# A change to a kernel

A Trainium2 kernel in Tile for eight cores. Each change is traced through the code before it is run; then its result is given, and at the end why.

## The inputs

From the reference program:

~~~python
D_MODEL = 1024
BATCH = 1
SEQ = 1024
DEPTH = 2
N_MIXERS = 2
N_LAYERS_A = (DEPTH + N_MIXERS - 1) // N_MIXERS
N_LAYERS_B = DEPTH // N_MIXERS
LRU_WIDTH = D_MODEL
LRU_HEADS = 4
LRU_HEAD_DIM = LRU_WIDTH // LRU_HEADS
CONV_WIDTH = 4
LRU_C = 8.0
MIN_RAD = 0.9
MAX_RAD = 0.999
POOL_WINDOWS = (2, 4, 8, 16)
POOL_GROUPS = len(POOL_WINDOWS)
POOL_GROUP_DIM = D_MODEL // POOL_GROUPS
D_FF = 4 * D_MODEL
N_MOD = 6
EPS = 1e-6
kernel_name = "hybrid_rglru_multiscale_pool_adaln"
_drawn_inputs = setup_float32
def setup_float32(seed: int = 0) -> dict:
    key = jax.random.key(0)
    ks = jax.random.split(key, 26)
    f32 = jnp.float32
    nrm = lambda k, shape, s: (jax.random.normal(k, shape, f32) * s)
    d, w, hd, na, nb = D_MODEL, LRU_WIDTH, LRU_HEAD_DIM, N_LAYERS_A, N_LAYERS_B
    rad = jnp.sqrt(jax.random.uniform(ks[15], (na, w), f32, MIN_RAD ** 2, MAX_RAD ** 2))
    return {
        "x": nrm(ks[0], (BATCH, SEQ, d), 1.0),
        "c": nrm(ks[1], (BATCH, d), 1.0),
        "w_mod": nrm(ks[2], (DEPTH, d, N_MOD * d), 0.5 * d ** -0.5),
        "b_mod": nrm(ks[3], (DEPTH, N_MOD * d), 0.02),
        "norm_mix_g": 1.0 + nrm(ks[4], (DEPTH, d), 0.05),
        "norm_ffn_g": 1.0 + nrm(ks[5], (DEPTH, d), 0.05),
        "lru_w_y": nrm(ks[6], (na, d, w), d ** -0.5),
        "lru_b_y": nrm(ks[7], (na, w), 0.02),
        "lru_w_in": nrm(ks[8], (na, d, w), d ** -0.5),
        "lru_b_in": nrm(ks[9], (na, w), 0.02),
        "lru_conv_w": nrm(ks[10], (na, CONV_WIDTH, w), CONV_WIDTH ** -0.5),
        "lru_conv_b": nrm(ks[11], (na, w), 0.02),
        "lru_w_a": nrm(ks[12], (na, LRU_HEADS, hd, hd), hd ** -0.5),
        "lru_b_a": nrm(ks[13], (na, LRU_HEADS, hd), 0.02),
        "lru_w_x": nrm(ks[14], (na, LRU_HEADS, hd, hd), hd ** -0.5),
        "lru_b_x": nrm(ks[16], (na, LRU_HEADS, hd), 0.02),
        "lru_lambda": jnp.log(rad) - jnp.log1p(-rad),
        "lru_w_out": nrm(ks[17], (na, w, d), w ** -0.5),
        "lru_b_out": nrm(ks[18], (na, d), 0.02),
        "pool_w": nrm(ks[19], (nb, POOL_GROUPS, POOL_GROUP_DIM, POOL_GROUP_DIM), POOL_GROUP_DIM ** -0.5),
        "pool_scale": 1.0 + nrm(ks[20], (nb, d), 0.1),
        "ffn_w1": nrm(ks[21], (DEPTH, d, D_FF), d ** -0.5),
        "ffn_w2": nrm(ks[22], (DEPTH, D_FF, d), D_FF ** -0.5),
        "final_norm_g": 1.0 + nrm(ks[23], (d,), 0.05),
    }
def setup_float32(seed=0):
    import zlib
    import numpy as np
    out = dict(_drawn_inputs(seed))
    spreads = {}
    factors = {'norm_mix_g': 3.223,
     'lru_b_y': 8.0,
     'lru_b_in': 5.359,
     'lru_conv_b': 5.288,
     'lru_b_a': 8.0,
     'lru_b_x': 8.0,
     'lru_b_out': 8.0,
     'norm_ffn_g': 3.31,
     'pool_scale': 3.232}
    for name, (base, spread) in spreads.items():
        noise = np.random.default_rng([zlib.crc32(name.encode()), seed]).standard_normal(out[name].shape)
        drawn = base * np.exp(spread * noise) if base else spread * noise
        out[name] = __import__('jax').numpy.asarray(drawn.astype(out[name].dtype))
    for name, factor in factors.items():
        out[name] = (out[name] * factor).astype(out[name].dtype)
    return out
def setup_inputs():
    return {k: jnp.asarray(v).astype(jnp.bfloat16) for k, v in setup_float32(0).items()}
~~~

## The kernel

This version passes the check below. Parts that the changes do not touch are left out, as marked.

~~~python
import numpy as np
import ml_dtypes
from concourse import mybir
import concourse.bass as bass
from concourse.libnrt import get_dma_mask_from_physical, logical_to_physical_core_id, PhysicalAddress
F32 = mybir.dt.float32
BF = mybir.dt.bfloat16
ALU = mybir.AluOpType
ACT = mybir.ActivationFunctionType
EPS = 1e-6
WINS = (2, 4, 8, 16)
def input_shard_spec():
    h = "hbm"
    return {
        "lru_w_y": (None, None, h), "lru_w_in": (None, None, h),
        "lru_b_y": (None, h), "lru_b_in": (None, h),
        "lru_conv_w": (None, None, h), "lru_conv_b": (None, h),
        "lru_w_a": (None, h, None, None), "lru_w_x": (None, h, None, None),
        "lru_b_a": (None, h, None), "lru_b_x": (None, h, None),
        "lru_lambda": (None, h), "lru_w_out": (None, h, None),
        "ffn_w1": (None, None, h), "ffn_w2": (None, h, None),
    }
# ... lines 23 to 48 left out
def kernel(tc, ins, outs):
    nc = tc.nc
    out = outs[0]
    POOL = mybir.EngineType.Pool
    EO = {POOL, mybir.EngineType.PE, mybir.EngineType.Activation, mybir.EngineType.DVE}
# ... lines 54 to 61 left out
    with es:
# ... lines 63 to 68 left out
        V, S, G, PE = nc.vector, nc.scalar, nc.gpsimd, nc.tensor
        def mm(name="mm"):
            return pp.tile([128, 512], F32, name=name, tag="mm")
        def sm(name="sm"):
            return ps.tile([128, 512], F32, name=name, tag="sm")
        def T(shape, dt, name, tag=None):
            return cp.tile(shape, dt, name=name, tag=tag or name)
        SYNC = mybir.DependencyInfo(mybir.DependencyClass.Sync, mybir.DependencyReason.DATA)
        issued = []
        pace = [4]
        def load(dst, src):
            i = nc.sync.dma_start(out=dst, in_=src)
            if len(issued) >= pace[0]:
                tc.add_manual_dep(i.ins, issued[-pace[0]], SYNC, reason="load pacing")
            issued.append(i.ins.name)
            return i
        def load_split(dst, src, n):
            k = dst.shape[1] // n
            for i in range(n):
                load(dst[:, i * k:(i + 1) * k], src[:, i * k:(i + 1) * k])
# ... lines 89 to 95 left out
        G.affine_select(out=idf[:], in_=idf[:], compare_op=ALU.not_equal, fill=1.0, base=0,
                        pattern=[[-1, 128]], channel_multiplier=1)
        dum = T([128, 1], F32, "dum")
        V.memset(dum[:], 1.0)
        ones = T([128, 128], BF, "ones")
        V.memset(ones[:], 1.0)
        def table(func):
            S.activation(dum[:], dum[:], func)
        lamr = T([4, 128], BF, "lamr")
        S.dma_start(out=lamr[:], in_=ins["lru_lambda"].rearrange("l (t p) -> (l t) p", p=128))
        crow = T([8, 128], BF, "crow")
        nc.sync.dma_start(out=crow[:], in_=ins["c"][0, :].rearrange("(t p) -> t p", p=128))
        wm1 = T([128, 8, 256], BF, "wm1")
        wmv = ins["w_mod"].rearrange("l (k p) e -> l p k e", p=128)
        for i in range(2):
            load(wm1[:, 4 * i:4 * i + 4, :], wmv[0, :, 4 * i:4 * i + 4, bass.ds(pid * 256, 256)])
        xtt = T([128, 2, 1024], BF, "xtt")
        xt = [xtt[:, i] for i in range(2)]
        xh = T([4, 1024], BF, "xh")
        gbase = (gpid // 2) * 256
        for i in range(2):
            G.dma_start(out=xt[i], in_=ins["x"][0, bass.ds(gbase + i * 128, 128), :])
        G.dma_start(out=xh[:], in_=ins["x"][0, bass.ds((gbase + 1020) % 1024, 4), :])
        bm1 = T([1, 256], BF, "bm1")
        nc.sync.dma_start(out=bm1[:], in_=ins["b_mod"][0:1, bass.ds(pid * 256, 256)])
        cst = T([128, 32], F32, "cst")
        nc.sync.dma_start(out=cst[:], in_=cst_d[bass.ds(pid, 1), :, :].rearrange("r p c -> (r p) c"))
        prmA = T([40, 128], BF, "prmA")
        prmB = T([44, 128], BF, "prmB")
        def rows_load(tile, srcs):
            a = 0
            for n, src in srcs:
                G.dma_start(out=tile[a:a + n, :], in_=src)
                a += n
        wyin = T([128, 2, 8, 512], BF, "wyin", tag="ev")
# ... lines 131 to 138 left out
        wmm = wp.tile([128, 8, 1280], BF, name="wmm", tag="wff")
# ... lines 140 to 149 left out
        def load_w1(l):
            w1[l] = wp.tile([128, 8, 2048], BF, name=f"w1_{l}", tag="wff")
            v = ins["ffn_w1"][l].rearrange("(k p) f -> p k f", p=128)
            for hf in range(2):
                for i in range(8):
                    if l == 1 and hf == 0 and i == 1:
                        pace[0] = 4
                    load(w1[l][:, i, hf * 1024:(hf + 1) * 1024], v[:, i, hf * 1024:(hf + 1) * 1024])
        def load_w2(l):
            w2[l] = wp.tile([128, 16, 1024], BF, name=f"w2_{l}", tag="wff")
            load_split(w2[l], ins["ffn_w2"][l].rearrange("(k p) f -> p k f", p=128), 16)
# ... lines 161 to 165 left out
        idb = T([128, 128], BF, "idb")
        V.tensor_copy(idb[:], idf[:])
        wps0 = [None]
        def warm(n):
            w_ = sm("warm")
            for i in range(n):
                PE.matmul(w_[:, 0:128], lhsT=ones[:], rhs=ones[:], start=True, stop=True)
        with tc.collective(replica_groups=[list(range(8))],
                           shared_outs=[rows1[:], rows2[:], pfx[:], qr_m[:]],
                           sems=5) as cc0:
            cc = cc0
            sems = list(cc.sems)
            rows_load(prmA, (
                (16, ins["norm_mix_g"].rearrange("l (t p) -> (l t) p", p=128)),
                (4, ins["lru_b_in"].rearrange("l (t p) -> (l t) p", p=128)),
                (16, ins["lru_conv_w"].rearrange("l k (t p) -> (l k t) p", p=128)),
                (4, ins["lru_conv_b"].rearrange("l (t p) -> (l t) p", p=128)),
            ))
            epst = T([128, 1], F32, "epst")
            V.memset(epst[:], EPS)
            table(ACT.Tanh)
            cth = T([8, 128], F32, "cth")
# ... lines 188 to 190 left out
            V.scalar_tensor_tensor(out=cs[:], in0=cth[:], scalar=1.0, in1=crow[:], op0=ALU.add, op1=ALU.mult)
            V.scalar_tensor_tensor(out=la[:], in0=lamr[:], scalar=-1.0, in1=lamr[:], op0=ALU.mult, op1=ALU.max)
            le = T([4, 128], F32, "le")
            S.activation(le[:], la[:], ACT.Exp, scale=-1.0)
            ll = T([4, 128], F32, "ll")
            S.activation(ll[:], le[:], ACT.Ln, bias=1.0)
            table(ACT.Sqrt)
            cps = sm("cps")
            PE.transpose(cps[:, 0:8], cs[:], idf[0:8, 0:8])
            condT = T([128, 8], BF, "condT")
            V.tensor_scalar(condT[:], cps[:, 0:8], 0.5, None, ALU.mult)
            m1ps = sm("m1ps")
            for k in range(8):
                PE.matmul(m1ps[0:1, 0:256], lhsT=condT[:, k:k + 1], rhs=wm1[:, k, :], start=k == 0, stop=k == 7)
            lm = T([4, 128], F32, "lm")
            V.tensor_scalar(lm[:], lamr[:], 0.0, None, ALU.min)
            lw = T([4, 128], F32, "lw")
            V.tensor_scalar(lw[:], le[:], 1.0, 1.0, ALU.add, ALU.subtract)
            lz = T([4, 128], F32, "lz")
            V.tensor_scalar(lz[:], lw[:], 0.0, None, ALU.is_equal)
            V.tensor_tensor(lw[:], lw[:], lz[:], ALU.add)
            ss = [T([128, 1], F32, f"ss{i}") for i in range(3)]
            rs = [T([128, 1], F32, f"rs{i}") for i in range(3)]
            junk0 = T([128, 1024], BF, "junk0", tag="gl")
            junk1 = T([128, 1024], BF, "junk1", tag="xc")
            mrow = T([1, 256], F32, "mrow")
            V.tensor_tensor(mrow[:], m1ps[0:1, 0:256], bm1[:], ALU.add)
# ... lines 218 to 224 left out
                (8, ins["lru_b_out"].rearrange("l (t p) -> (l t) p", p=128)),
                (8, ins["pool_scale"].rearrange("l (t p) -> (l t) p", p=128)),
            ))
            S.activation(junk0[:], xt[0], ACT.Square, accum_out=ss[0][:])
            V.scalar_tensor_tensor(out=junk1[:], in0=xt[1], scalar=1.0, in1=xt[1], op0=ALU.mult, op1=ALU.mult, accum_out=ss[1][:])
            S.activation(rs[0][:], ss[0][:], ACT.Sqrt, scale=1.0 / 1024, bias=epst[:])
            S.activation(rs[1][:], ss[1][:], ACT.Sqrt, scale=1.0 / 1024, bias=epst[:])
            S.activation(junk0[0:4, :], xh[:], ACT.Square, accum_out=ss[2][0:4, :])
            S.activation(rs[2][0:4, :], ss[2][0:4, :], ACT.Sqrt, scale=1.0 / 1024, bias=epst[0:4, :])
            table(ACT.Exp)
            xn = [T([128, 1024], BF, "xn0"), T([128, 1024], BF, "xn1"), T([4, 1024], BF, "xn2")]
            for i, (src, np_) in enumerate(((xt[0], 128), (xt[1], 128), (xh[:], 4))):
                V.reciprocal(rs[i][:np_], rs[i][:np_])
                V.tensor_scalar(xn[i][:], src, rs[i][:np_], None, ALU.mult)
            xTb = T([128, 8, 256], BF, "xTb")
            rts = [mm("rt") for _ in range(2)]
            for i in range(2):
                for d in range(8):
                    rtb = rts[d // 4][:].bitcast(BF).rearrange("p (a c) -> p a c", a=4)
                    PE.transpose(rtb[:, d % 4, i * 128:(i + 1) * 128], xt[i][:, d * 128:(d + 1) * 128], idb[:])
            for b in range(2):
                S.copy(xTb[:, 4 * b:4 * b + 4, :], rts[b][:].bitcast(BF).rearrange("p (a c) -> p a c", a=4))
            hts = [mm("ht") for _ in range(2)]
            htb = [h_[:].bitcast(BF).rearrange("p (a c) -> p a c", a=4) for h_ in hts]
            def ht_tr(i):
                for d in (0, 4, 1, 5, 2, 6, 3, 7):
                    PE.transpose(htb[d // 4][:, d % 4, i * 128:(i + 1) * 128], xn[i][:, d * 128:(d + 1) * 128], idb[:])
            ht_tr(0)
            ppa = mm("ppa")
            PE.transpose(ppa[:].bitcast(BF)[:, 0:40], prmA[:], idb[0:40, 0:40])
            PA = T([128, 40], F32, "PA")
            V.tensor_copy(PA[:], ppa[:].bitcast(BF)[:, 0:40])
            ht_tr(1)
            htx = mm("htx")
            hxb = htx[:].bitcast(BF)[:, 0:32].rearrange("p (d c) -> p d c", c=4)
            for d in range(8):
                PE.transpose(hxb[:, d, :], xn[2][:, d * 128:(d + 1) * 128], idb[0:4, 0:4])
            dg = T([128, 16, 128], BF, "dg")
            def diag(q):
                V.tensor_scalar(dg[:, q, :], idb[:], PA[:, 20 + q:21 + q], None, ALU.mult)
            mtp = sm("mtp")
            PE.transpose(mtp[:, 0:8], rows1[:, 0:128], idf[0:8, 0:8])
            PE.transpose(mtp[:, 8:16], rows1[:, 128:256], idf[0:8, 0:8])
            warm(14)
            mt1 = T([128, 16], F32, "mt1")
            V.tensor_copy(mt1[:].rearrange("p (r a) -> p r a", a=2), mtp[:, 0:16].rearrange("p (a r) -> p r a", a=2))
            A0 = T([128, 8], F32, "A0")
            V.scalar_tensor_tensor(out=A0[:], in0=mt1[:, 8:16], scalar=1.0, in1=PA[:, 0:8], op0=ALU.add, op1=ALU.mult)
            hT = T([128, 8, 260], BF, "hT")
            hx = T([128, 8, 4], F32, "hx")
            V.tensor_tensor(hx[:], hxb, A0[:].unsqueeze(2).broadcast_to([128, 8, 4]), ALU.mult)
            V.tensor_tensor(hT[:, :, 0:4], hx[:], mt1[:, 0:8].unsqueeze(2).broadcast_to([128, 8, 4]), ALU.add)
            for d in range(4):
                V.tensor_scalar(hT[:, d, 4:260], htb[0][:, d, :], A0[:, d:d + 1], mt1[:, d:d + 1], ALU.mult, ALU.add)
                e = d + 4
                S.activation(hT[:, e, 4:260], htb[1][:, d, :], ACT.Identity, bias=mt1[:, e:e + 1], scale=A0[:, e:e + 1])
            for q in range(16):
                diag(q)
            V.reciprocal(lw[:], lw[:])
            V.tensor_tensor(ll[:], ll[:], lz[:], ALU.add)
            V.tensor_tensor(lw[:], lw[:], le[:], ALU.mult)
            V.tensor_tensor(ll[:], ll[:], lw[:], ALU.mult)
            V.tensor_tensor(ll[:], lm[:], ll[:], ALU.subtract)
            xr = T([128, 4, 260], BF, "xr")
            for fp in range(2):
                xp = [mm("xin") for _ in range(2)]
                for ki, k in enumerate((0, 4, 1, 5, 2, 6, 3, 7)):
                    for a in range(2):
                        f = 2 * fp + a
                        PE.matmul(xp[a][:, 0:260], lhsT=win[:, k, f * 128:(f + 1) * 128], rhs=hT[:, k, :], start=ki == 0, stop=ki == 7)
                f = 2 * fp
                S.activation(xr[:, f, :], xp[0][:, 0:260], ACT.Identity, bias=PA[:, 16 + f:17 + f])
                V.tensor_scalar(xr[:, f + 1, :], xp[1][:, 0:260], PA[:, 17 + f:18 + f], None, ALU.add)
                G.tensor_scalar(xr[:, f:f + 2, 0:4], xr[:, f:f + 2, 0:4], cst[:, 24:25], None, ALU.mult)
            ygp = []
            def wy_mm(f):
                p_ = mm("yg")
                for k in range(8):
                    PE.matmul(p_[:, 0:256], lhsT=wy[:, k, f * 128:(f + 1) * 128], rhs=hT[:, k, 4:260], start=k == 0, stop=k == 7)
                ygp.append(p_)
            ppb = sm("ppb")
            PE.transpose(ppb[:].bitcast(BF)[:, 0:44], prmB[:], idb[0:44, 0:44])
            PB = T([128, 44], F32, "PB")
# ... lines 308 to 315 left out
            def conv(f):
                p_ = sm("cv")
                for k in range(4):
                    PE.matmul(p_[:, 0:256], lhsT=dg[:, k * 4 + f, :], rhs=xr[:, f, 1 + k:257 + k], start=k == 0, stop=k == 3)
                if f % 2:
                    V.tensor_scalar(xc[:, f, :], p_[:, 0:256], PA[:, 36 + f:37 + f], None, ALU.add)
                else:
                    S.activation(xc[:, f, :], p_[:, 0:256], ACT.Identity, bias=PA[:, 36 + f:37 + f])
            thr = T([128, 4, 256], F32, "thr")
            thi = T([128, 4, 256], F32, "thi")
            thsum = T([128, 4], F32, "thsum")
            av = thr
            tl = T([128, 4, 256], F32, "tl")
            uu = thi
            snd = T([128, 8], F32, "snd")
            def gate(f):
                hh, jt = f // 2, f % 2
                p_ = mm("gate")
                for g, w in enumerate((wa, wx)):
                    for it in range(2):
                        PE.matmul(p_[:, g * 256:g * 256 + 256], lhsT=w[:, 2 * hh + it, jt * 128:(jt + 1) * 128],
                                  rhs=xc[:, 2 * hh + it, :], start=it == 0, stop=it == 1)
                S.activation(thr[:, f, :], p_[:, 0:256], ACT.Tanh, bias=bah[:, f:f + 1], scale=0.5, accum_out=thsum[:, f:f + 1])
                S.activation(thi[:, f, :], p_[:, 256:512], ACT.Tanh, bias=bah[:, 4 + f:5 + f], scale=0.5)
                V.tensor_scalar(thr[:, f, :], thr[:, f, :], 1.0, k2[:, f:f + 1], ALU.add, ALU.mult)
                V.scalar_tensor_tensor(out=uu[:, f, :], in0=thi[:, f, :], scalar=1.0, in1=xc[:, f, :], op0=ALU.add, op1=ALU.mult)
            def head(hh):
                hs_ = slice(2 * hh, 2 * hh + 2)
                S.activation(tl[:, hs_, :], thr[:, hs_, :], ACT.Tanh, scale=-0.5)
                S.activation(av[:, hs_, :], thr[:, hs_, :], ACT.Exp)
            def head_u(hh):
                hs_ = slice(2 * hh, 2 * hh + 2)
                V.scalar_tensor_tensor(out=uu[:, hs_, :], in0=av[:, hs_, :], scalar=1.0, in1=uu[:, hs_, :], op0=ALU.add, op1=ALU.mult)
            for f in range(3):
                conv(f)
            gate(0)
            conv(3)
            gate(1)
            wy_mm(0)
            head(0)
            gate(2)
            gate(3)
            head(1)
            ts_ = T([128, 4], F32, "ts_")
            V.scalar_tensor_tensor(out=ts_[:], in0=thsum[:], scalar=256.0, in1=k2[:], op0=ALU.add, op1=ALU.mult)
            S.activation(snd[:, 0:4], ts_[:], ACT.Exp)
            head_u(0)
            for f in range(1, 4):
                wy_mm(f)
            def mod_mm(q0, n):
                mp = sm("mp")
                for q in range(n):
                    for k in range(8):
                        PE.matmul(mp[:, q:q + 1], lhsT=wmm[:, k, (q0 + q) * 128:(q0 + q + 1) * 128], rhs=condT[:, k:k + 1], start=k == 0, stop=k == 7)
                return mp
            def mod_rows(q0, n, bias, rows, sem, mp):
                if q0 == 0:
                    ms = T([128, n], F32, f"ms{q0}")
                    V.tensor_copy(ms[:], mp[:, 0:n])
                else:
                    ms = mp
                mt = sm("mt")
                PE.transpose(mt[0:n, 0:128], ms[:], idf[:])
                mr = T([n, 128], F32, f"mr{q0}")
                V.tensor_tensor(mr[:], mt[0:n, 0:128], bias[:], ALU.add)
                inc = cc.remote_dma_broadcast_einops(rows[:], mr[:], remote_sem=sem, repeat="R q p -> S (R q) p")
                cc.wait_inc(sem, inc, acquire=[rows[:]])
            for hh in range(2):
                S.activation(tl[:, 2 * hh:2 * hh + 2, :], tl[:, 2 * hh:2 * hh + 2, :], ACT.Sqrt)
            mod_rows(0, 4, bm2, rows2, sems[2], mod_mm(0, 4))
            warm(46)
            head_u(1)
            G.tensor_tensor(uu[:, 1, :], uu[:, 1, :], tl[:, 1, :], ALU.mult)
            G.tensor_tensor(uu[:, 3, :], uu[:, 3, :], tl[:, 3, :], ALU.mult)
            V.tensor_tensor(uu[:, 0, :], uu[:, 0, :], tl[:, 0, :], ALU.mult)
            V.tensor_tensor(uu[:, 2, :], uu[:, 2, :], tl[:, 2, :], ALU.mult)
            for f in (0, 1, 2, 3):
                V.tensor_tensor_scan(tl[:, f, :], av[:, f, :], uu[:, f, :], 0.0, ALU.mult, ALU.add)
            V.tensor_copy(snd[:, 4:8].unsqueeze(2), tl[:, :, 255:256])
            pt = sm("pt")
            PE.transpose(pt[0:8, 0:128], snd[:], idf[:])
            prow = T([8, 128], F32, "prow")
# ... lines 398 to 416 left out
            def ffn_mod(l, sc, sh):
                V.scalar_tensor_tensor(out=Af[l][:], in0=sc, scalar=1.0, in1=PB[:, 12 + 8 * l:20 + 8 * l], op0=ALU.add, op1=ALU.mult)
                V.tensor_copy(shb[l][:], sh)
            ffn_mod(0, scf0, shf0)
            gbo = T([128, 8], F32, "gbo")
            V.scalar_tensor_tensor(out=gbo[:], in0=gtm0, scalar=1.0, in1=PB[:, 28:36], op0=ALU.mult, op1=ALU.mult)
            for i in range(4):
                G.memset(ev[:, 2 * i:2 * i + 2, :].bitcast(F32), 0.0)
            G.memset(qr_l[:].bitcast(F32), 0.0)
            pb = sm("pb")
            PE.transpose(pb[:, 0:64], pfx[:], idf[0:64, 0:64])
            warm(40)
# ... lines 429 to 431 left out
            def cb(a, b):
                return cst[:, a:b].unsqueeze(1).broadcast_to([128, 4, 8])
# ... lines 434 to 437 left out
            V.tensor_tensor_scan(hin[:].rearrange("p q r -> p (q r)"), Am[:].rearrange("p q r -> p (q r)"),
                                 Em[:].rearrange("p q r -> p (q r)"), 0.0, ALU.mult, ALU.add)
            yv = T([128, 4, 256], BF, "yv", tag="xn0")
            def yvf(f):
                V.scalar_tensor_tensor(out=yv[:, f, :], in0=tl[:, f, :], scalar=0.5, in1=gl[:, f, :], op0=ALU.mult, op1=ALU.mult)
            for f in range(4):
                V.tensor_tensor_scan(tl[:, f, :], av[:, f, :], uu[:, f, :], hin[:, f, 7:8], ALU.mult, ALU.add)
                if f:
                    yvf(f - 1)
            yvf(3)
            def sibling(arm, dst, src, sem):
                peer = int(arm) ^ 1
                pa = PhysicalAddress.from_phys(peer)
                mask = get_dma_mask_from_physical(int(arm), peer)
                parts = [(dst, src, mask)]
                if int(arm) == 127:
                    low = mask & -mask
                    while bin(low).count("1") < 8:
                        low |= (mask & ~low) & -(mask & ~low)
                    h_ = dst.shape[0] // 2
                    parts = [(dst[0:h_], src[0:h_], low), (dst[h_:2 * h_], src[h_:2 * h_], mask & ~low)]
                for d_, s_, m_ in parts:
                    cc.remote_dma(d_, s_, remote_sem=sem, pid=pa.pnc, routing_id=pa.rid, dma_engine_mask=m_)
            def pair_send(dst, src, sem):
                for arm in tc.SwitchCoreId([POOL], n=128):
                    sibling(arm, dst, src, sem)
                cc.wait_inc(sem, 16, acquire=[dst])
# ... lines 465 to 468 left out
            for f in range(4):
                for d in range(8):
                    PE.matmul(wps[d // 2][:, (d % 2) * 256:(d % 2) * 256 + 256], lhsT=wout[:, f, d * 128:(d + 1) * 128],
                              rhs=yv[:, f, :], start=(f == 0 and d % 2 == 0), stop=f == 3, skip_group_check=True)
            x1 = T([128, 8, 256], F32, "x1")
            def own(d):
                src = wps[d // 2][:, (d % 2) * 256:(d % 2) * 256 + 256]
                V.scalar_tensor_tensor(out=x1[:, d, :], in0=src, scalar=gtm0[:, d:d + 1], in1=xTb[:, d, :], op0=ALU.mult, op1=ALU.add)
            for half in range(2):
                def qmd(d):
                    src = wps[d // 2][:, (d % 2) * 256:(d % 2) * 256 + 256]
                    S.activation(qm[:, d, :], src, ACT.Identity, scale=gtm0[:, d:d + 1], bias=gbo[:, d:d + 1])
                b = 4 * half
                qmd(b)
                qmd(b + 1)
                own(b + 2)
                own(b + 3)
                qmd(b + 2)
                qmd(b + 3)
                own(b)
                own(b + 1)
                sl = slice(4 * half, 4 * half + 4)
                pair_send(qr_m[:, sl, :], qm[:, sl, :], sems[3 + half])
            mp1p = mod_mm(4, 6)
            mp1 = T([128, 6], F32, "mp1")
            S.copy(mp1[:], mp1p[:, 0:6])
            warm(30)
            V.tensor_copy(xA[:, :, 256:257], shb[0][:].unsqueeze(2))
            def norm_x(d, l):
                S.activation(xA[:, d, 0:256], x1[:, d, :], ACT.Copy, scale=Af[l][:, d:d + 1])
            def norm_sq(d):
                if d < 5:
                    V.tensor_tensor(sqb[:, d, :], x1[:, d, :], x1[:, d, :], ALU.mult)
                else:
                    S.activation(sqb[:, d, :], x1[:, d, :], ACT.Square)
            us = T([128, 16, 256], BF, "us", tag="wout")
            cv = [T([128, 16], F32, f"cv{l}") for l in range(2)]
            def ffn_up(l, extra=None):
                s_ = rot.tile([128, 256], F32, name="s_", tag="s_", bufs=1)
                NG = 5
                grp = [mm("up") for _ in range(NG)]
                stp = sm("stp")
                def stat(k):
                    PE.matmul(stp[:, 0:256], lhsT=ones[:], rhs=sqb[:, k, :], start=k == 0, stop=k == 7)
                pend = []
                def second():
                    while pend:
                        f, t_ = pend.pop()
                        if f % 2:
                            S.activation(t_[:], t_[:], ACT.Relu)
                            S.activation(us[:, f, :], t_[:], ACT.Square)
                        else:
                            V.scalar_tensor_tensor(out=us[:, f, :], in0=t_[:], scalar=0.0, in1=t_[:], op0=ALU.max, op1=ALU.mult)
                def evac(f, p_):
                    S.copy(cv[l][:, f:f + 1], p_[:, 256:257])
                    t_ = rot.tile([128, 256], BF, name="t_", tag="t_", bufs=3)
                    V.scalar_tensor_tensor(out=t_[:], in0=s_[:], scalar=cv[l][:, f:f + 1], in1=p_[:, 0:256], op0=ALU.mult, op1=ALU.add)
                    second()
                    pend.append((f, t_))
                for k in range(8):
                    for f in range(NG):
                        PE.matmul(grp[f][:, 0:257], lhsT=w1[l][:, k, f * 128:(f + 1) * 128], rhs=xA[:, k, 0:257], start=k == 0, stop=k == 7)
                    if k >= 2:
                        stat(k - 2)
                stat(6)
                stat(7)
                mse = rot.tile([128, 256], F32, name="mse", tag="mse", bufs=1)
                V.tensor_scalar(mse[:], stp[:, 0:256], 1.0 / 1024, EPS, ALU.mult, ALU.add)
                S.activation(s_[:], mse[:], ACT.Sqrt)
                for f in range(NG):
                    evac(f, grp[f])
# ... lines 540 to 557 left out
        with tc.collective(replica_groups=[list(range(8))], shared_outs=[rows3[:], qr_f[:], qr_l[:], zh[:], ev[:]], sems=19) as cc1:
            cc = cc1
            sf, sz, sl_, sg = list(cc.sems[0:5]), cc.sems[5], list(cc.sems[6:10]), list(cc.sems[10:18])
            for d in range(8):
                last = V.tensor_tensor(x1[:, d, :], x1[:, d, :], qr_m[:, d, :], ALU.add)
                norm_x(d, 0)
            issued.append(last.ins.name)
            pace[0] = 1
# ... lines 566 to 568 left out
            mt3 = T([128, 48], F32, "mt3")
            shm1, scm1, gtm1, shf1, scf1, gtf1 = (mt3[:, 8 * i:8 * i + 8] for i in range(6))
            A1 = T([128, 8], F32, "A1")
            gs1 = T([128, 8], F32, "gs1")
            wpA = wpl
            g_hi = T([48, 128], BF, "g_hi")
            g_lo = T([48, 128], BF, "g_lo")
            def layer1_mod(f):
                if f == 6:
                    mod_rows(4, 6, bm3, rows3, cc.sems[18], mp1)
                if f != 13:
                    return
                mp3 = sm("mp3")
                PE.transpose(mp3[:, 0:48], rows3[:], idf[0:48, 0:48])
                V.tensor_copy(mt3[:], mp3[:, 0:48])
                ffn_mod(1, scf1, shf1)
                V.tensor_copy(g_hi[:], rows3[:])
                V.tensor_tensor(g_lo[:], rows3[:], g_hi[:], ALU.subtract)
                V.scalar_tensor_tensor(out=A1[:], in0=scm1, scalar=1.0, in1=PA[:, 8:16], op0=ALU.add, op1=ALU.mult)
                V.tensor_tensor(gs1[:], gtm1, PB[:, 36:44], ALU.mult)
                G.tensor_copy(bandA[:], bandG[:])
                G.tensor_copy(bandA[:, :, 0:16], bfx[:, :, 0:16])
            mse = ffn_up(0, layer1_mod)
            load_w2(1)
            r2 = rot.tile([128, 256], F32, name="r2", tag="jk", bufs=1)
# ... lines 594 to 597 left out
            def arrive(ds):
                for d in ds:
                    V.tensor_tensor(xb2[:, d, :], x1[:, d, :], qr_f[:, d, :], ALU.add)
                    S.activation(sqb[:, d, :], xb2[:, d, :], ACT.Square)
            def arrive2(ds):
                for d in ds:
                    V.tensor_tensor(x2[:, d, :], x1[:, d, :], qr_f[:, d, :], ALU.add)
# ... lines 605 to 627 left out
            def zmm(g):
                for tt in range(2):
                    for i in range(2):
                        PE.matmul(zps[tt][g // 2][:, (g % 2) * 256:(g % 2) * 256 + 256], lhsT=xb2[:, 2 * g + i, tt * 128:(tt + 1) * 128],
                                  rhs=wpA[:, 2 * g + i, :], start=i == 0, stop=i == 1)
            for g in range(3):
                zmm(g)
            def sstm(ds):
                for d in ds:
                    for tt in range(2):
                        PE.matmul(sst[:, tt:tt + 1], lhsT=sqb[:, d, tt * 128:(tt + 1) * 128], rhs=ones[:, 0:1],
                                  start=d == 0 and tt == 0, stop=d == 7, skip_group_check=True)
# ... lines 640 to 645 left out
            for half in range(2):
                gp = mm("gp")
                for t in range(4):
                    R = 40 + 4 * half + t
                    for i, part in enumerate((g_hi, g_lo)):
                        PE.matmul(gp[:, t * 128:(t + 1) * 128], lhsT=idb[0:48, R:R + 1].broadcast_to([48, 128]), rhs=part[:], start=i == 0, stop=i == 1)
                gps.append(gp)
            rst = T([128, 2], F32, "rst")
            V.tensor_scalar(rst[:], sst[:, 0:2], 1.0 / 1024, EPS, ALU.mult, ALU.add)
            S.activation(rst[:], rst[:], ACT.Sqrt)
            V.reciprocal(rst[:], rst[:])
            zs = [T([128, 1024], BF, f"zs{tt}", tag=("xr", "xc")[tt]) for tt in range(2)]
            for tt in (1, 0):
                S.activation(zs[tt][:, 0:512], zps[tt][0][:], ACT.Copy, scale=rst[:, tt:tt + 1])
                V.tensor_scalar(zs[tt][:, 512:1024], zps[tt][1][:], rst[:, tt:tt + 1], None, ALU.mult)
            for half in range(2):
                S.copy(gtb[:, half * 512:(half + 1) * 512], gps[half][:])
            arrive2((6, 7))
            for arm in tc.SwitchCoreId([POOL], n=128):
# ... lines 665 to 669 left out
                src = logical_to_physical_core_id(arm.logical - r + (r + 6) % 8, arm.node_id_4)
                cc.wait_inc(sz, bin(get_dma_mask_from_physical(src, int(arm))).count("1"), acquire=[zh[:]])
            x3 = x1
            pos = []
            def halo(jp):
                for a in range(2):
                    jt = 2 * jp + a
                    o = a * 256
                    js = slice(jt * 128, (jt + 1) * 128)
                    PE.matmul(pos[jp][:, o:o + 16], lhsT=zh[:, js], rhs=bfx[0:16, jp, 16:32], start=False, stop=True, skip_group_check=True)
# ... lines 680 to 691 left out
            for jp in range(4):
                p_ = pos[jp]
                if jp == 0:
                    halo(2)
                    halo(3)
                    warm(24)
                for a in range(2):
                    d = 2 * jp + a
                    V.scalar_tensor_tensor(out=x3[:, d, :], in0=p_[:, a * 256:a * 256 + 256], scalar=gs1[:, d:d + 1], in1=x2[:, d, :], op0=ALU.mult, op1=ALU.add)
                    norm_x(d, 1)
            for d in range(8):
# ... lines 703 to 774 left out
~~~

## The check

Each version is built for the chip and then run in the instruction-level simulator with its race detector on. The run must end, and the outputs must be finite and agree with the reference within bounds. A version can fail by a data race, a semaphore race, a deadlock, NaN or inf, wrong values, a read of memory that it has not written, or a refusal by the build. The simulator fills memory that was never written with NaN and refuses most reads of bytes that still belong to an earlier tile. Tile gives a tile its slot at its first write; tiles of one tag take their slots in the order in which the code first writes them, while other ready work may be reordered; a deadlock over slots is found when the kernel is built. The race detector takes semaphore waits and drains, with what follows from them, as order. Queue order serves between TensorE's matmuls and transposes, except in the row-tile case below; on another engine it does not order a compute instruction's write after an earlier compute instruction's read, whatever the distance. It also counts as data races, when nothing orders them, two engines on one PSUM bank and 32-partition quadrant, reads included; two matmuls from different row tiles of one tiling mode into one bank and quadrant; and two Pool instructions in which different Q7 cores both read or both write the same 16 partitions, the cores being counted from each operand's start partition. A wait on an engine's compute instruction covers its earlier compute instructions. Most reads of SBUF or PSUM bytes last written under another tensor's name are refused, padding included.

## Change 1, to the kernel above

~~~diff
--- before.py
+++ after.py
@@ -109,6 +109,8 @@
         wmv = ins["w_mod"].rearrange("l (k p) e -> l p k e", p=128)
         for i in range(2):
             load(wm1[:, 4 * i:4 * i + 4, :], wmv[0, :, 4 * i:4 * i + 4, bass.ds(pid * 256, 256)])
+        gmr = T([16, 128], BF, "gmr")
+        nc.sync.dma_start(out=gmr[:], in_=ins["norm_mix_g"].rearrange("l (t p) -> (l t) p", p=128))
         xtt = T([128, 2, 1024], BF, "xtt")
         xt = [xtt[:, i] for i in range(2)]
         xh = T([4, 1024], BF, "xh")
@@ -120,7 +122,7 @@
         nc.sync.dma_start(out=bm1[:], in_=ins["b_mod"][0:1, bass.ds(pid * 256, 256)])
         cst = T([128, 32], F32, "cst")
         nc.sync.dma_start(out=cst[:], in_=cst_d[bass.ds(pid, 1), :, :].rearrange("r p c -> (r p) c"))
-        prmA = T([40, 128], BF, "prmA")
+        prmA = T([24, 128], BF, "prmA")
         prmB = T([44, 128], BF, "prmB")
         def rows_load(tile, srcs):
             a = 0
@@ -176,7 +178,6 @@
             cc = cc0
             sems = list(cc.sems)
             rows_load(prmA, (
-                (16, ins["norm_mix_g"].rearrange("l (t p) -> (l t) p", p=128)),
                 (4, ins["lru_b_in"].rearrange("l (t p) -> (l t) p", p=128)),
                 (16, ins["lru_conv_w"].rearrange("l k (t p) -> (l k t) p", p=128)),
                 (4, ins["lru_conv_b"].rearrange("l (t p) -> (l t) p", p=128)),
@@ -195,20 +196,25 @@
             ll = T([4, 128], F32, "ll")
             S.activation(ll[:], le[:], ACT.Ln, bias=1.0)
             table(ACT.Sqrt)
+            warm(20)
             cps = sm("cps")
             PE.transpose(cps[:, 0:8], cs[:], idf[0:8, 0:8])
             condT = T([128, 8], BF, "condT")
             V.tensor_scalar(condT[:], cps[:, 0:8], 0.5, None, ALU.mult)
+            warm(9)
             m1ps = sm("m1ps")
             for k in range(8):
                 PE.matmul(m1ps[0:1, 0:256], lhsT=condT[:, k:k + 1], rhs=wm1[:, k, :], start=k == 0, stop=k == 7)
-            lm = T([4, 128], F32, "lm")
+            lm = T([4, 128], F32, "lm", tag="la")
             V.tensor_scalar(lm[:], lamr[:], 0.0, None, ALU.min)
             lw = T([4, 128], F32, "lw")
             V.tensor_scalar(lw[:], le[:], 1.0, 1.0, ALU.add, ALU.subtract)
             lz = T([4, 128], F32, "lz")
             V.tensor_scalar(lz[:], lw[:], 0.0, None, ALU.is_equal)
             V.tensor_tensor(lw[:], lw[:], lz[:], ALU.add)
+            V.reciprocal(lw[:], lw[:])
+            V.tensor_tensor(lw[:], lw[:], le[:], ALU.mult)
+            V.tensor_tensor(ll[:], ll[:], lz[:], ALU.add)
             ss = [T([128, 1], F32, f"ss{i}") for i in range(3)]
             rs = [T([128, 1], F32, f"rs{i}") for i in range(3)]
             junk0 = T([128, 1024], BF, "junk0", tag="gl")
@@ -225,43 +231,59 @@
                 (8, ins["lru_b_out"].rearrange("l (t p) -> (l t) p", p=128)),
                 (8, ins["pool_scale"].rearrange("l (t p) -> (l t) p", p=128)),
             ))
+            htx = mm("htx")
+            hxb = htx[:].bitcast(BF)[:, 0:32].rearrange("p (d c) -> p d c", c=4)
+            hxs = T([128, 8, 4], BF, "hxs")
+            hsq = T([128, 8, 4], BF, "hsq")
+            hsp = sm("hsp")
+            def halo_tr():
+                for d in range(8):
+                    PE.transpose(hxb[:, d, :], xh[:, d * 128:(d + 1) * 128], idb[0:4, 0:4])
+            def halo_st():
+                for d in range(8):
+                    PE.matmul(hsp[:, 0:4], lhsT=ones[:], rhs=hsq[:, d, :], start=d == 0, stop=d == 7)
             S.activation(junk0[:], xt[0], ACT.Square, accum_out=ss[0][:])
             V.scalar_tensor_tensor(out=junk1[:], in0=xt[1], scalar=1.0, in1=xt[1], op0=ALU.mult, op1=ALU.mult, accum_out=ss[1][:])
             S.activation(rs[0][:], ss[0][:], ACT.Sqrt, scale=1.0 / 1024, bias=epst[:])
             S.activation(rs[1][:], ss[1][:], ACT.Sqrt, scale=1.0 / 1024, bias=epst[:])
-            S.activation(junk0[0:4, :], xh[:], ACT.Square, accum_out=ss[2][0:4, :])
-            S.activation(rs[2][0:4, :], ss[2][0:4, :], ACT.Sqrt, scale=1.0 / 1024, bias=epst[0:4, :])
-            table(ACT.Exp)
-            xn = [T([128, 1024], BF, "xn0"), T([128, 1024], BF, "xn1"), T([4, 1024], BF, "xn2")]
-            for i, (src, np_) in enumerate(((xt[0], 128), (xt[1], 128), (xh[:], 4))):
-                V.reciprocal(rs[i][:np_], rs[i][:np_])
-                V.tensor_scalar(xn[i][:], src, rs[i][:np_], None, ALU.mult)
             xTb = T([128, 8, 256], BF, "xTb")
             rts = [mm("rt") for _ in range(2)]
-            for i in range(2):
+            def rt_tr(i):
                 for d in range(8):
                     rtb = rts[d // 4][:].bitcast(BF).rearrange("p (a c) -> p a c", a=4)
                     PE.transpose(rtb[:, d % 4, i * 128:(i + 1) * 128], xt[i][:, d * 128:(d + 1) * 128], idb[:])
-            for b in range(2):
-                S.copy(xTb[:, 4 * b:4 * b + 4, :], rts[b][:].bitcast(BF).rearrange("p (a c) -> p a c", a=4))
+            rt_tr(0)
+            halo_tr()
+            V.tensor_copy(hxs[:], hxb)
+            V.tensor_tensor(hsq[:], hxs[:], hxs[:], ALU.mult)
+            rt_tr(1)
+            halo_st()
+            gmp = mm("gmp")
+            PE.transpose(gmp[:].bitcast(BF)[:, 0:16], gmr[:], idb[0:16, 0:16])
+            gm = T([128, 16], F32, "gm")
+            hst = T([128, 4], F32, "hst")
+            S.activation(hst[:], hsp[:, 0:4], ACT.Sqrt, scale=1.0 / 1024, bias=epst[:])
+            table(ACT.Exp)
+            xn = [T([128, 1024], BF, "xn0"), T([128, 1024], BF, "xn1")]
+            for i in range(2):
+                V.reciprocal(rs[i][:], rs[i][:])
+                V.tensor_scalar(xn[i][:], xt[i], rs[i][:], None, ALU.mult)
+            V.reciprocal(hst[:], hst[:])
+            V.tensor_tensor(ll[:], ll[:], lw[:], ALU.mult)
+            V.tensor_tensor(ll[:], lm[:], ll[:], ALU.subtract)
             hts = [mm("ht") for _ in range(2)]
             htb = [h_[:].bitcast(BF).rearrange("p (a c) -> p a c", a=4) for h_ in hts]
             def ht_tr(i):
                 for d in (0, 4, 1, 5, 2, 6, 3, 7):
                     PE.transpose(htb[d // 4][:, d % 4, i * 128:(i + 1) * 128], xn[i][:, d * 128:(d + 1) * 128], idb[:])
             ht_tr(0)
-            ppa = mm("ppa")
-            PE.transpose(ppa[:].bitcast(BF)[:, 0:40], prmA[:], idb[0:40, 0:40])
-            PA = T([128, 40], F32, "PA")
-            V.tensor_copy(PA[:], ppa[:].bitcast(BF)[:, 0:40])
             ht_tr(1)
-            htx = mm("htx")
-            hxb = htx[:].bitcast(BF)[:, 0:32].rearrange("p (d c) -> p d c", c=4)
-            for d in range(8):
-                PE.transpose(hxb[:, d, :], xn[2][:, d * 128:(d + 1) * 128], idb[0:4, 0:4])
+            V.tensor_copy(gm[:], gmp[:].bitcast(BF)[:, 0:16])
+            hxn = T([128, 8, 4], F32, "hxn")
+            V.tensor_tensor(hxn[:], hxs[:], hst[:].unsqueeze(1).broadcast_to([128, 8, 4]), ALU.mult)
             dg = T([128, 16, 128], BF, "dg")
             def diag(q):
-                V.tensor_scalar(dg[:, q, :], idb[:], PA[:, 20 + q:21 + q], None, ALU.mult)
+                V.tensor_scalar(dg[:, q, :], idb[:], PA[:, 4 + q:5 + q], None, ALU.mult)
             mtp = sm("mtp")
             PE.transpose(mtp[:, 0:8], rows1[:, 0:128], idf[0:8, 0:8])
             PE.transpose(mtp[:, 8:16], rows1[:, 128:256], idf[0:8, 0:8])
@@ -269,22 +291,23 @@
             mt1 = T([128, 16], F32, "mt1")
             V.tensor_copy(mt1[:].rearrange("p (r a) -> p r a", a=2), mtp[:, 0:16].rearrange("p (a r) -> p r a", a=2))
             A0 = T([128, 8], F32, "A0")
-            V.scalar_tensor_tensor(out=A0[:], in0=mt1[:, 8:16], scalar=1.0, in1=PA[:, 0:8], op0=ALU.add, op1=ALU.mult)
+            V.scalar_tensor_tensor(out=A0[:], in0=mt1[:, 8:16], scalar=1.0, in1=gm[:, 0:8], op0=ALU.add, op1=ALU.mult)
             hT = T([128, 8, 260], BF, "hT")
             hx = T([128, 8, 4], F32, "hx")
-            V.tensor_tensor(hx[:], hxb, A0[:].unsqueeze(2).broadcast_to([128, 8, 4]), ALU.mult)
+            V.tensor_tensor(hx[:], hxn[:], A0[:].unsqueeze(2).broadcast_to([128, 8, 4]), ALU.mult)
             V.tensor_tensor(hT[:, :, 0:4], hx[:], mt1[:, 0:8].unsqueeze(2).broadcast_to([128, 8, 4]), ALU.add)
             for d in range(4):
                 V.tensor_scalar(hT[:, d, 4:260], htb[0][:, d, :], A0[:, d:d + 1], mt1[:, d:d + 1], ALU.mult, ALU.add)
                 e = d + 4
                 S.activation(hT[:, e, 4:260], htb[1][:, d, :], ACT.Identity, bias=mt1[:, e:e + 1], scale=A0[:, e:e + 1])
-            for q in range(16):
+            ppa = mm("ppa")
+            PE.transpose(ppa[:].bitcast(BF)[:, 0:24], prmA[:], idb[0:24, 0:24])
+            PA = T([128, 24], F32, "PA")
+            V.tensor_copy(PA[:], ppa[:].bitcast(BF)[:, 0:24])
+            for b in range(2):
+                S.copy(xTb[:, 4 * b:4 * b + 4, :], rts[b][:].bitcast(BF).rearrange("p (a c) -> p a c", a=4))
+            for q in (0, 4, 8, 12, 1, 5, 9, 13):
                 diag(q)
-            V.reciprocal(lw[:], lw[:])
-            V.tensor_tensor(ll[:], ll[:], lz[:], ALU.add)
-            V.tensor_tensor(lw[:], lw[:], le[:], ALU.mult)
-            V.tensor_tensor(ll[:], ll[:], lw[:], ALU.mult)
-            V.tensor_tensor(ll[:], lm[:], ll[:], ALU.subtract)
             xr = T([128, 4, 260], BF, "xr")
             for fp in range(2):
                 xp = [mm("xin") for _ in range(2)]
@@ -293,8 +316,11 @@
                         f = 2 * fp + a
                         PE.matmul(xp[a][:, 0:260], lhsT=win[:, k, f * 128:(f + 1) * 128], rhs=hT[:, k, :], start=ki == 0, stop=ki == 7)
                 f = 2 * fp
-                S.activation(xr[:, f, :], xp[0][:, 0:260], ACT.Identity, bias=PA[:, 16 + f:17 + f])
-                V.tensor_scalar(xr[:, f + 1, :], xp[1][:, 0:260], PA[:, 17 + f:18 + f], None, ALU.add)
+                S.activation(xr[:, f, :], xp[0][:, 0:260], ACT.Identity, bias=PA[:, f:f + 1])
+                V.tensor_scalar(xr[:, f + 1, :], xp[1][:, 0:260], PA[:, f + 1:f + 2], None, ALU.add)
+                if fp == 0:
+                    for q in (2, 6, 10, 14, 3, 7, 11, 15):
+                        diag(q)
                 G.tensor_scalar(xr[:, f:f + 2, 0:4], xr[:, f:f + 2, 0:4], cst[:, 24:25], None, ALU.mult)
             ygp = []
             def wy_mm(f):
@@ -318,9 +344,9 @@
                 for k in range(4):
                     PE.matmul(p_[:, 0:256], lhsT=dg[:, k * 4 + f, :], rhs=xr[:, f, 1 + k:257 + k], start=k == 0, stop=k == 3)
                 if f % 2:
-                    V.tensor_scalar(xc[:, f, :], p_[:, 0:256], PA[:, 36 + f:37 + f], None, ALU.add)
+                    V.tensor_scalar(xc[:, f, :], p_[:, 0:256], PA[:, 20 + f:21 + f], None, ALU.add)
                 else:
-                    S.activation(xc[:, f, :], p_[:, 0:256], ACT.Identity, bias=PA[:, 36 + f:37 + f])
+                    S.activation(xc[:, f, :], p_[:, 0:256], ACT.Identity, bias=PA[:, 20 + f:21 + f])
             thr = T([128, 4, 256], F32, "thr")
             thi = T([128, 4, 256], F32, "thi")
             thsum = T([128, 4], F32, "thsum")
@@ -351,16 +377,15 @@
             gate(0)
             conv(3)
             gate(1)
-            wy_mm(0)
+            gate(2)
             head(0)
-            gate(2)
             gate(3)
             head(1)
             ts_ = T([128, 4], F32, "ts_")
             V.scalar_tensor_tensor(out=ts_[:], in0=thsum[:], scalar=256.0, in1=k2[:], op0=ALU.add, op1=ALU.mult)
             S.activation(snd[:, 0:4], ts_[:], ACT.Exp)
             head_u(0)
-            for f in range(1, 4):
+            for f in range(4):
                 wy_mm(f)
             def mod_mm(q0, n):
                 mp = sm("mp")
@@ -388,8 +413,8 @@
             G.tensor_tensor(uu[:, 1, :], uu[:, 1, :], tl[:, 1, :], ALU.mult)
             G.tensor_tensor(uu[:, 3, :], uu[:, 3, :], tl[:, 3, :], ALU.mult)
             V.tensor_tensor(uu[:, 0, :], uu[:, 0, :], tl[:, 0, :], ALU.mult)
-            V.tensor_tensor(uu[:, 2, :], uu[:, 2, :], tl[:, 2, :], ALU.mult)
-            for f in (0, 1, 2, 3):
+            G.tensor_tensor(uu[:, 2, :], uu[:, 2, :], tl[:, 2, :], ALU.mult)
+            for f in (0, 1, 3, 2):
                 V.tensor_tensor_scan(tl[:, f, :], av[:, f, :], uu[:, f, :], 0.0, ALU.mult, ALU.add)
             V.tensor_copy(snd[:, 4:8].unsqueeze(2), tl[:, :, 255:256])
             pt = sm("pt")
@@ -419,7 +444,7 @@
                 V.tensor_copy(shb[l][:], sh)
             ffn_mod(0, scf0, shf0)
             gbo = T([128, 8], F32, "gbo")
-            V.scalar_tensor_tensor(out=gbo[:], in0=gtm0, scalar=1.0, in1=PB[:, 28:36], op0=ALU.mult, op1=ALU.mult)
+            V.scalar_tensor_tensor(out=gbo[:], in0=gtm0, scalar=0.5, in1=PB[:, 28:36], op0=ALU.mult, op1=ALU.mult)
             for i in range(4):
                 G.memset(ev[:, 2 * i:2 * i + 2, :].bitcast(F32), 0.0)
             G.memset(qr_l[:].bitcast(F32), 0.0)
@@ -442,9 +467,7 @@
                 V.scalar_tensor_tensor(out=yv[:, f, :], in0=tl[:, f, :], scalar=0.5, in1=gl[:, f, :], op0=ALU.mult, op1=ALU.mult)
             for f in range(4):
                 V.tensor_tensor_scan(tl[:, f, :], av[:, f, :], uu[:, f, :], hin[:, f, 7:8], ALU.mult, ALU.add)
-                if f:
-                    yvf(f - 1)
-            yvf(3)
+                yvf(f)
             def sibling(arm, dst, src, sem):
                 peer = int(arm) ^ 1
                 pa = PhysicalAddress.from_phys(peer)
@@ -471,33 +494,28 @@
                     PE.matmul(wps[d // 2][:, (d % 2) * 256:(d % 2) * 256 + 256], lhsT=wout[:, f, d * 128:(d + 1) * 128],
                               rhs=yv[:, f, :], start=(f == 0 and d % 2 == 0), stop=f == 3, skip_group_check=True)
             x1 = T([128, 8, 256], F32, "x1")
-            def own(d):
+            def qmd(d):
                 src = wps[d // 2][:, (d % 2) * 256:(d % 2) * 256 + 256]
-                V.scalar_tensor_tensor(out=x1[:, d, :], in0=src, scalar=gtm0[:, d:d + 1], in1=xTb[:, d, :], op0=ALU.mult, op1=ALU.add)
+                if d % 4 < 2:
+                    S.activation(qm[:, d, :], src, ACT.Identity, scale=gtm0[:, d:d + 1], bias=gbo[:, d:d + 1])
+                else:
+                    V.tensor_scalar(qm[:, d, :], src, gtm0[:, d:d + 1], gbo[:, d:d + 1], ALU.mult, ALU.add)
             for half in range(2):
-                def qmd(d):
-                    src = wps[d // 2][:, (d % 2) * 256:(d % 2) * 256 + 256]
-                    S.activation(qm[:, d, :], src, ACT.Identity, scale=gtm0[:, d:d + 1], bias=gbo[:, d:d + 1])
-                b = 4 * half
-                qmd(b)
-                qmd(b + 1)
-                own(b + 2)
-                own(b + 3)
-                qmd(b + 2)
-                qmd(b + 3)
-                own(b)
-                own(b + 1)
+                for d in range(4 * half, 4 * half + 4):
+                    qmd(d)
                 sl = slice(4 * half, 4 * half + 4)
                 pair_send(qr_m[:, sl, :], qm[:, sl, :], sems[3 + half])
             mp1p = mod_mm(4, 6)
             mp1 = T([128, 6], F32, "mp1")
             S.copy(mp1[:], mp1p[:, 0:6])
-            warm(30)
+            warm(14)
             V.tensor_copy(xA[:, :, 256:257], shb[0][:].unsqueeze(2))
             def norm_x(d, l):
                 S.activation(xA[:, d, 0:256], x1[:, d, :], ACT.Copy, scale=Af[l][:, d:d + 1])
             def norm_sq(d):
-                if d < 5:
+                if d < 3:
+                    G.tensor_tensor(sqb[:, d, :], x1[:, d, :], x1[:, d, :], ALU.mult)
+                elif d < 5:
                     V.tensor_tensor(sqb[:, d, :], x1[:, d, :], x1[:, d, :], ALU.mult)
                 else:
                     S.activation(sqb[:, d, :], x1[:, d, :], ACT.Square)
@@ -528,10 +546,9 @@
                 for k in range(8):
                     for f in range(NG):
                         PE.matmul(grp[f][:, 0:257], lhsT=w1[l][:, k, f * 128:(f + 1) * 128], rhs=xA[:, k, 0:257], start=k == 0, stop=k == 7)
-                    if k >= 2:
-                        stat(k - 2)
-                stat(6)
-                stat(7)
+                    if k >= 3 and k < 7:
+                        stat(2 * k - 6)
+                        stat(2 * k - 5)
                 mse = rot.tile([128, 256], F32, name="mse", tag="mse", bufs=1)
                 V.tensor_scalar(mse[:], stp[:, 0:256], 1.0 / 1024, EPS, ALU.mult, ALU.add)
                 S.activation(s_[:], mse[:], ACT.Sqrt)
@@ -559,6 +576,8 @@
             cc = cc1
             sf, sz, sl_, sg = list(cc.sems[0:5]), cc.sems[5], list(cc.sems[6:10]), list(cc.sems[10:18])
             for d in range(8):
+                if d % 4 == 0:
+                    V.tensor_tensor(x1[:, d:d + 4, :], xTb[:, d:d + 4, :], qm[:, d:d + 4, :], ALU.add)
                 last = V.tensor_tensor(x1[:, d, :], x1[:, d, :], qr_m[:, d, :], ALU.add)
                 norm_x(d, 0)
             issued.append(last.ins.name)
@@ -571,8 +590,8 @@
             A1 = T([128, 8], F32, "A1")
             gs1 = T([128, 8], F32, "gs1")
             wpA = wpl
-            g_hi = T([48, 128], BF, "g_hi")
-            g_lo = T([48, 128], BF, "g_lo")
+            g_hi = T([48, 128], BF, "g_hi", tag="prmB")
+            g_lo = T([48, 128], BF, "g_lo", tag="prmA")
             def layer1_mod(f):
                 if f == 6:
                     mod_rows(4, 6, bm3, rows3, cc.sems[18], mp1)
@@ -584,7 +603,7 @@
                 ffn_mod(1, scf1, shf1)
                 V.tensor_copy(g_hi[:], rows3[:])
                 V.tensor_tensor(g_lo[:], rows3[:], g_hi[:], ALU.subtract)
-                V.scalar_tensor_tensor(out=A1[:], in0=scm1, scalar=1.0, in1=PA[:, 8:16], op0=ALU.add, op1=ALU.mult)
+                V.scalar_tensor_tensor(out=A1[:], in0=scm1, scalar=1.0, in1=gm[:, 8:16], op0=ALU.add, op1=ALU.mult)
                 V.tensor_tensor(gs1[:], gtm1, PB[:, 36:44], ALU.mult)
                 G.tensor_copy(bandA[:], bandG[:])
                 G.tensor_copy(bandA[:, :, 0:16], bfx[:, :, 0:16])
@@ -655,9 +674,11 @@
             S.activation(rst[:], rst[:], ACT.Sqrt)
             V.reciprocal(rst[:], rst[:])
             zs = [T([128, 1024], BF, f"zs{tt}", tag=("xr", "xc")[tt]) for tt in range(2)]
-            for tt in (1, 0):
-                S.activation(zs[tt][:, 0:512], zps[tt][0][:], ACT.Copy, scale=rst[:, tt:tt + 1])
-                V.tensor_scalar(zs[tt][:, 512:1024], zps[tt][1][:], rst[:, tt:tt + 1], None, ALU.mult)
+            for g in range(4):
+                cs_ = slice(g * 256, g * 256 + 256)
+                po_ = slice((g % 2) * 256, (g % 2) * 256 + 256)
+                S.activation(zs[1][:, cs_], zps[1][g // 2][:, po_], ACT.Copy, scale=rst[:, 1:2])
+                V.tensor_scalar(zs[0][:, cs_], zps[0][g // 2][:, po_], rst[:, 0:1], None, ALU.mult)
             for half in range(2):
                 S.copy(gtb[:, half * 512:(half + 1) * 512], gps[half][:])
             arrive2((6, 7))
@@ -694,7 +715,6 @@
                 if jp == 0:
                     halo(2)
                     halo(3)
-                    warm(24)
                 for a in range(2):
                     d = 2 * jp + a
                     V.scalar_tensor_tensor(out=x3[:, d, :], in0=p_[:, a * 256:a * 256 + 256], scalar=gs1[:, d:d + 1], in1=x2[:, d, :], op0=ALU.mult, op1=ALU.add)
~~~

### Trace

1. Hunks in order.
 - `gmr` [16,128] BF, loaded on the sync queue; `prmA` shrinks to 24 rows and loses `norm_mix_g`.
 - `warm(20)` and `warm(9)` take "sm" tiles. `lm` takes tag "la". The `lw`/`ll` chain moves earlier.
 - The halo is transposed raw into `htx`, squared into `hsq`, and summed into `hsp` ("sm"); new `gmp` ("mm"), `gm`, `hst`, `hxs`, `hxn`. `rts` are evacuated later; `ppa` moves later. `PA` columns are renumbered.
 - `diag` splits in two groups, `wy_mm(0)` moves after the gates, `uu[:, 2, :]` moves to Pool, scans run 0,1,3,2.
 - `gbo` uses 0.5; `qmd` splits over S and V; `own` goes, and `x1` is formed from `xTb` and `qm` in cc1.
 - `norm_sq` uses Pool for d<3; `stat` is re-paced; `warm(30)` becomes 14.
 - `g_hi`/`g_lo` take tags "prmB"/"prmA"; A1 reads `gm`; `zs` goes by quarter columns; `warm(24)` goes.

2. Does every `PA` column still match? The old rows were 0–15 mix gain, 16–19 b_in, 20–35 conv_w, 36–39 conv_b. The new rows are 0–3, 4–19, 20–23. `diag(q)` reads `4 + q`: q=0 gives 4, q=7 gives 11, q=15 gives 19. The bias of `xr` reads `f` and `f + 1`, with f=0 and 2, so 0..3. `conv` reads `20 + f`, so 20..23. A0 reads `gm[:, 0:8]` and A1 `gm[:, 8:16]`, the layer rows of the 16-row load. All visible uses agree.

3. Is `PA` written before its readers? `V.tensor_copy(PA[:], ...)` precedes the first diag group and the `xr` evacuation. `dg[:, k * 4 + f, :]` for f=0 needs 0,4,8,12 and for f=1 needs 1,5,9,13, from the first group. The second group, 2,6,10,14,3,7,11,15, is traced inside `fp == 0`. All sixteen precede `conv(0)`.

4. Halo arithmetic. `halo_tr` writes `hxb[:, d, :]`, 4 BF elements at byte 8d, from `xh[:, d*128:(d+1)*128]`. The Trainium skill says a 2-byte transpose writes aligned pairs correctly when runs are even and 4-byte aligned; 8d and length 4 meet that. `halo_st` multiplies `ones` by `hsq[:, d, :]`, d=0 starting and d=7 stopping, so each of the 128 output partitions holds the sum of 1024 squares for 4 tokens. `hst` takes sqrt(sum/1024 + eps), then the reciprocal. `hst[:].unsqueeze(1)` broadcasts over d, giving [128,8,4]. `hx = hxn * A0`, then the shift is added. This equals the old halo up to rounding. All inputs of `hxn` and `hx` now lie in SBUF, start partition 0.

5. Can "mm" slots lock? The pool's depth is in left-out lines. First-write order is rt0, rt1, htx, gmp, ht0, ht1, ppa, xin. `htx` frees after `V.tensor_copy(hxs[:], hxb)`, before `xn` on the Vector queue; `gmp` frees after the `gm` copy. The rts free only at `S.copy(xTb...)`, traced after `ppa`. Does that copy need `ppa`? It needs only the rt transposes; the S instructions before it need ht, `A0` and `mt1`, whose PE work precedes `ppa`. Thus if `ppa` had to wait for rt0's slot, the release would still come. The old code also had six such tiles in this stretch (2 rt, 2 ht, ppa, htx). No cycle in what is printed.

6. "sm" order: warm, cps, warm, m1ps, hsp, mtp. `warm` tiles have no reader and are released after their matmuls. `cps` frees at `condT`, `m1ps` at `mrow`, `hsp` at `hst`. Each releaser needs nothing later in the tag. Closed.

7. Reused tags. `la` is last read by `S.activation(le[:], la[:], ACT.Exp...)`, traced before `lm`'s write. Its allocation is left out, but the slot is sized to the largest tile. `prmA` is last read by the ppa transpose and `prmB` by ppb; `g_hi` and `g_lo` are first written in `layer1_mod(13)`, much later, and the slot grows to fit. Rows 44–47 of `g_hi` are written by `V.tensor_copy(g_hi[:], rows3[:])`, all 48 rows, before the gp matmuls. `g_lo` is likewise fully written.

8. The log chain. Old: lw+lz, 1/lw, ll+lz, lw*le, ll*lw, lm-ll. New: lw+lz, 1/lw, lw*le, ll+lz, ll*lw, lm-ll. The operands are the same, and nothing visible rewrites `le` or `lz` between.

9. Gates. `gate(2)` reads `xc` rows 2 and 3; conv(2) and conv(3) are traced before. `head(0)` writes `av`, which is `thr`, for f=0,1 after `gate(1)`; `gate(2)` touches f=2. `thsum` is complete before `ts_`. `wy_mm` still runs f=0..3, so `ygp` keeps its order; `wyin` still has its readers before `ev`'s memset. The code that consumes `ygp` is not visible.

10. Pool work on `uu[:, 2, :]`: SBUF operands, start partition 0, like its neighbours for f=1 and 3, so each Q7 core stays on its 16 partitions. `head_u(1)` and the Sqrt precede; the scan follows as a tracked cross-engine dependency. The order 0,1,3,2 has no carry between f. `norm_sq` on Pool reads `x1` and writes `sqb`, both operands of SBUF matmul and DVE work, so the PSUM ban does not apply.

11. Mixer output. Old: x1 = xTb + own product, then plus the peer's product with the full `gbo`. New: each core's `qm` carries half of `gbo`, so xTb + qm + qr_m contains gtm0·b_out once. `lru_b_out` is not sharded, so both halves agree. Rounding the own product through `qm` (dtype not visible) adds an error like that already on the received product.
 Banks: d=0,1 are wps[0] on S; 2,3 wps[1] on V; 4,5 wps[2] on S; 6,7 wps[3] on V. No bank has two engines.

12. Later reads of `qm` and `xTb`. For d=0, x1[:, 0:4] is written before `qr_m` is added to row 0; for d=4, x1[:, 4:8] before row 4. d=1 and d=7 find their rows written. `x1` has no earlier reader. Could a successor in the tag of `qm` or `xTb` be written meanwhile? The visible writes between are `mp1`, warm's PSUM and `xA`; the tags of `qm` and `xA` are left out, so a clash can be neither shown nor excluded. The remote send also only reads `qm`, so two reads do not conflict.

13. `stat`: k=3 gives 0,1; k=4 gives 2,3; k=5 gives 4,5; k=6 gives 6,7. All eight, start at 0 and stop at 7, before `mse` reads `stp`.

14. `zs`: g=0 maps to bank 0 columns 0:256, g=1 to 256:512, g=2 to bank 1 columns 0:256, g=3 to 256:512, matching `zmm`. S reads only zps[1] and V only zps[0], different tiles. `zs` is fully written. Inlined `yvf(f)` follows its scan.

15. Space: new tiles add a few hundred bytes per partition, while the retagged tiles leave; growth is negative.

16. No fault was found. The riskiest new access is the late read of `qm` and `xTb` in cc1, ordered by Tile's tracking with `x1` rows written first; the line `V.tensor_tensor(x1[:, d:d + 4, :], ...)` before each `qr_m` add closes the visible part. The forecast is a pass, with unseen tags as the remaining doubt.

Verdict before the run: it passes the check (chance of passing: 83 in 100).

### Result

The version passed the check.

## Why change 1 passed

A near version read memory that it had not written, or went out of bounds:

~~~text
concourse.bass_interp.WorkerFailure: Worker process crashed during simulation: 1 (exit code 1), 2 (exit code 1), 3 (exit code 1), 4 (exit code 1), 5 (exit code 1), 6 (exit code 1), 7 (exit code 1), 8 (exit code 1)
Worker 1 raised RuntimeError: Attempt to read data for psum tensor htx_311 (id: 5) accessed memory that's uninitialized
(The other workers' errors are in this exception's `raised`, and on stderr.)
~~~

From that version to this one:

~~~diff
--- before.py
+++ after.py
@@ -246,6 +246,4 @@
             V.scalar_tensor_tensor(out=junk1[:], in0=xt[1], scalar=1.0, in1=xt[1], op0=ALU.mult, op1=ALU.mult, accum_out=ss[1][:])
             S.activation(rs[0][:], ss[0][:], ACT.Sqrt, scale=1.0 / 1024, bias=epst[:])
-            V.tensor_copy(hxs[:], hxb)
-            V.tensor_tensor(hsq[:], hxs[:], hxs[:], ALU.mult)
             S.activation(rs[1][:], ss[1][:], ACT.Sqrt, scale=1.0 / 1024, bias=epst[:])
             xTb = T([128, 8, 256], BF, "xTb")
@@ -257,4 +255,6 @@
             rt_tr(0)
             halo_tr()
+            V.tensor_copy(hxs[:], hxb)
+            V.tensor_tensor(hsq[:], hxs[:], hxs[:], ALU.mult)
             rt_tr(1)
             halo_st()
~~~

The riskiest place is the new early read of the halo's PSUM tile. `htx` gets its data only when `halo_tr()` is called; defining that function writes nothing. The passing version calls `halo_tr()` before `V.tensor_copy(hxs[:], hxb)`. Its loop over d = 0..7 fills four BF elements each, the whole 32-element view that the copy reads. Dependencies follow the traced order, so the copy waits for those transposes, and `hsq`, then `halo_st()`, follow it.

The near version traced the copy and the square before `rt_tr(0)` and `halo_tr()`. At that point no instruction had written `htx`, so nothing made the copy wait. The message names `htx_311` as uninitialized PSUM; the copy is the only printed line of the changed kernel that reads `hxb`, and moving it below `halo_tr()` removed the refusal.

The deciding rule, that a `V.tensor_copy` may not read never-written PSUM bytes, is the check's, and the message shows it. In the kernel before the change, the eight transposes into `hxb` stood before `V.tensor_tensor(hx[:], hxb, ...)`, which protected it. On a chip the near order would pick up whatever PSUM held (not run).

The trace in hindsight. The forecast was right, but no step compares the copy's place with the `halo_tr()` call, which is what the near version broke. Steps 4 and 5 cover the layout, arithmetic and slot release of `htx`; step 16 names `qm` and `xTb` as riskiest.

Step 5, "also had six such tiles": the new stretch has seven (rt0, rt1, htx, gmp, ht0, ht1, ppa). Step 7, "the slot grows to fit": 128 BF values are 256 bytes per partition for `prmA`, `prmB`, `g_hi` and `g_lo` alike. Step 12, "The visible writes between are": `mod_mm(4, 6)` also writes `mp`, and the peer's send writes `qr_m`.

Steps 5, 9 and 12 left pool depth, `ygp`'s use and tags to left-out lines; the pass settles these for this check.

To carry over. When a PSUM read is moved earlier and its transposes are put in a helper function, check that the helper's call, not its definition, is traced before the first read.
